# A change to a kernel

A Trainium2 kernel in raw Bass. Each change is traced through the code before it is run; then its result is given, and at the end why.

## The inputs

From the reference program:

~~~python
D_MODEL = 1024
BATCH = 1
SEQ = 512
DEPTH = 2
D_MIX = D_MODEL
POOL_WINDOWS = (2, 4, 8, 16)
POOL_GROUPS = len(POOL_WINDOWS)
POOL_WIDTH = D_MIX // 4
POOL_CH = POOL_WIDTH // POOL_GROUPS
SG_HEADS = 4
SG_WIDTH = D_MIX // 4
SG_DIM = SG_WIDTH // SG_HEADS
SG_CHUNK = 128
MLA_HEADS = 8
MLA_WIDTH = D_MIX - POOL_WIDTH - SG_WIDTH
V_DIM = MLA_WIDTH // MLA_HEADS
QK_NOPE = 64
QK_ROPE = 32
Q_LORA = D_MODEL // 4
KV_LORA = D_MODEL // 8
ROPE_THETA = 10000.0
Q_BLOCK = 128
ATTN_SCALE = (QK_NOPE + QK_ROPE) ** -0.5
IN_SPLITS = (POOL_WIDTH,
             POOL_WIDTH + SG_WIDTH,
             POOL_WIDTH + 2 * SG_WIDTH,
             POOL_WIDTH + 2 * SG_WIDTH + Q_LORA,
             POOL_WIDTH + 2 * SG_WIDTH + Q_LORA + KV_LORA)
N_IN = POOL_WIDTH + 2 * SG_WIDTH + Q_LORA + KV_LORA + QK_ROPE
N_EXPERTS = 64
TOP_K = 8
N_EXPERT_GROUPS = 8
TOPK_GROUPS = 4
EXPERT_FF = D_MODEL // 4
SHARED_FF = EXPERT_FF
ROUTED_SCALE = 2.5
EXPERT_BLOCK = 128
EPS = 1e-6
~~~

The reference program's inputs, by name, type and shape:

~~~text
x: float32 [1, 512, 1024]
c: float32 [1, 1024]
positions: int32 [1, 512]
w_ada: float32 [2, 1024, 6144]
b_ada: float32 [2, 6144]
w_in: float32 [2, 1024, 1184]
w_pool: float32 [2, 4, 64, 64]
pool_scale: float32 [2, 256]
w_spatial: float32 [2, 4, 128, 128]
b_spatial: float32 [2, 4, 128]
g_q: float32 [2, 256]
w_uq: float32 [2, 256, 768]
g_kv: float32 [2, 128]
w_ukv: float32 [2, 128, 1024]
w_out: float32 [2, 1024, 1024]
w_router: float32 [2, 1024, 64]
router_bias: float32 [2, 64]
w_gate: float32 [2, 64, 1024, 256]
w_up: float32 [2, 64, 1024, 256]
w_down: float32 [2, 64, 256, 1024]
ws_gate: float32 [2, 1024, 256]
ws_up: float32 [2, 1024, 256]
ws_down: float32 [2, 256, 1024]
final_gain: float32 [1024]
~~~

## The kernel

This version passes the check below. Parts that the changes do not touch are left out, as marked.

~~~python
from contextlib import ExitStack
import numpy as np
import concourse.bass as bass
from concourse import mybir
ALU = mybir.AluOpType
ACT = mybir.ActivationFunctionType
AX = mybir.AxisListType.X
F32 = mybir.dt.float32
F32R = mybir.dt.float32r
BF16 = mybir.dt.bfloat16
I32 = mybir.dt.int32
U32 = mybir.dt.uint32
P = 128
D = 1024
DC = D // P
T = 512
TJ = T // P
# ... lines 18 to 27 left out
E, TOPK, NG, PER_G, TOPG = 64, 8, 8, 8, 4
FF = 256
EPS = 1e-6
LANE = P // 2
GROUPS = E // 4
# ... lines 33 to 44 left out
def lay_constants():
# ... lines 46 to 55 left out
    put("ident", np.eye(P))
# ... lines 57 to 61 left out
    for g, w in enumerate(WINDOWS):
# ... lines 63 to 93 left out
def wait(eng, sem, value):
    if isinstance(value, int) and value <= 0:
        return
    eng.wait_ge(sem, value)
class Step:
    def __init__(self, half, par, kind, col, order, side=0, spare=False, down=(0, 0)):
        self.n, self.half, self.par = half * 2 + par, half, par
        self.kind, self.col, self.order, self.side, self.spare = kind, col, order, side, spare
        self.down_at, self.down_load = down
def group_steps(half, par, col, singles, pairs, downs):
    at = [(half + (par + i) // 2, (par + i) % 2) for i in range(3)]
    return [Step(*at[0], "one", col, singles * 2, 0, down=downs[0]), Step(*at[1], "one", col + 1, singles * 2 + 1, 1, down=downs[1]),
            Step(*at[2], "two", col + 2, pairs)]
def trunk(nc, ins, out, scratch):
# ... lines 108 to 110 left out
    with stack:
# ... lines 112 to 115 left out
        def sem(name):
            return stack.enter_context(nc.semaphore(name))
# ... lines 118 to 125 left out
        ident, ones = cst("ident"), cst("ones")
# ... lines 127 to 131 left out
        hT, hT_r = sb_both(stack, "hT", [P, DC, T])
# ... lines 133 to 138 left out
        bank = [stack.enter_context(nc.psum_tensor(f"bank{i}", [P, 512], F32)) for i in range(8)]
# ... lines 140 to 164 left out
        with start_block as block:
            @block.sync
            def _(sp):
                sp.dma_start(hT[:, 0, :].bitcast(I32), positions.to_broadcast([P, T])).then_inc(s_start, 16)
# ... lines 169 to 177 left out
            def _(dve):
# ... lines 179 to 184 left out
                link(dve.tensor_copy(identb[:], ident))
                link(dve.tensor_copy(causalb[:], cst("causal")))
                ang, turns, red = hT[:, 1, :], hT[:, 2, :], hT[:, 3, :]
                link(dve.tensor_copy(red, hT[:, 0, :].bitcast(I32)))
# ... lines 189 to 252 left out
def mixer(nc, ins, l, v):
    const, cst, x, mod, cos, sin, h, hT, mixT, stat, bank, dram = (
        v[k] for k in "const cst x mod cos sin h hT mixT stat bank dram".split())
    ident, ones, identb, causalb = v["ident"], v["ones"], v["identb"], v["causalb"]
# ... lines 257 to 259 left out
    with ExitStack() as stack:
        def sb(name, shape, dt=F32):
            return stack.enter_context(nc.sbuf_tensor(name, shape, dt))
# ... lines 263 to 293 left out
        v_att = hT[:, 0:4, :].rearrange("p j (h d) -> p j h d", h=HEADS)
        probs = h[:].rearrange("p a (b n) -> p (a b) n", b=2)
        probsT = hT[:, 4:8, :]
# ... lines 297 to 331 left out
        with nc.Block() as block:
            @block.sync
            def _(sp):
# ... lines 335 to 343 left out
                for g, cols in enumerate((slice(COL_CQ, NIN), slice(0, COL_CQ))):
# ... lines 345 to 368 left out
            def _(pool):
# ... lines 370 to 375 left out
                for n, c in enumerate(CHUNKS):
# ... lines 377 to 391 left out
            def _(act):
# ... lines 393 to 428 left out
                for j in range(TJ):
                    act.wait_ge(s_vatt, j + 1)
                    act.activation(hT[:, j, :], bank[4 + j % 2][:], ACT.Copy).then_inc(s_vatte, 1)
# ... lines 432 to 497 left out
            def _(dve):
# ... lines 499 to 527 left out
                def turned_lo(j):
                    dve.wait_ge(s_hT_hi, j + 1)
                    for b in range(2):
                        i = dve.tensor_tensor(hT_r[:, 4 * b:4 * b + 4, j * P:j * P + P], bank[2 * j + b][:].rearrange("p (c t) -> p c t", c=4),
                                              hT_hi[b][:, :, j * P:j * P + P].bitcast(F32), ALU.subtract)
                    i.then_inc(s_hT, 1)
                for j in range(TJ):
                    normed(j)
                for j in range(TJ):
                    turned_lo(j)
                for n, c in enumerate(CHUNKS):
# ... lines 539 to 632 left out
            def _(pe):
# ... lines 634 to 637 left out
                for j in range(TJ):
                    pe.wait_ge(s_h, j + 1)
                    for c in range(DC):
                        i = pe.transpose(bank[2 * j + c // 4][:, (c % 4) * P:(c % 4) * P + P], h[:, j % 2, c:D:DC], ident)
                    i.then_inc(s_hTps, 1)
                def product(to, left, right, passes=((0, 0), (1, 0), (0, 1))):
                    for n, c in enumerate(CHUNKS):
# ... lines 645 to 666 left out
                for b, col in enumerate((COL_CQ, COL_CQ + P, COL_CKV)):
# ... lines 668 to 670 left out
                for b, col in enumerate((COL_CQ, COL_CQ + P, COL_CKV)):
# ... lines 672 to 687 left out
                for hd in range(SGH):
                    i = pe.transpose(bank[7][:, hd * P:hd * P + P], w_sp[:, hd, :], ident)
# ... lines 690 to 692 left out
                for m in range(2):
                    if m == 1:
                        pe.wait_ge(s_kpe, 1)
                    for j in range(TJ):
                        for gg in range(2):
                            g = 2 * m + gg
                            dst = bank[2 + m][64 * gg:64 * gg + 64, j * P:j * P + P]
                            kind = 0 if j == 0 else 1
                            i = pe.matmul(dst, a_sb[:, j, g * 64:g * 64 + 64], const[:, at + (g * 3 + kind) * P:at + (g * 3 + kind + 1) * P],
# ... lines 702 to 719 left out
                for m in range(2):
                    pe.wait_ge(s_biased, m + 1)
                    for j in range(TJ):
                        i = pe.transpose(bank[m][:, j * P:j * P + P], gated[:, j, 2 * m:2 * m + 2, :].rearrange("p h d -> p (h d)"), ident)
# ... lines 724 to 748 left out
                def turn(n):
                    i = n % TJ
                    pe.wait_ge(s_prob, n + 1)
                    wait(pe, s_PTe, n)
                    for k in range(i + 1):
                        ins_ = pe.transpose(bank[5][:, k * P:k * P + P], probs[:, n % 4, k * P:k * P + P], ident)
                    ins_.then_inc(s_PT, 1)
# ... lines 756 to 764 left out
                for n in range(N_SOFT + 2):
# ... lines 766 to 769 left out
                    if n >= 2:
                        turn(n - 2)
# ... lines 772 to 798 left out
def experts(nc, ins, l, v):
    cst, x, mod, h, hT, mixT, stat, bank, dram = (v[k] for k in "cst x mod h hT mixT stat bank dram".split())
    ident, ones, cum_pairs = v["ident"], v["ones"], v["cum_pairs"]
    h2_dram, y_dram, gathered_dma, scattered_dma = v["h2_dram"], v["y_dram"], v["gathered_dma"], v["scattered_dma"]
    SHIFT2, SCALE2, GATE2 = 3, 4, 5
    with ExitStack() as stack:
        def sb(name, shape, dt=F32):
            return stack.enter_context(nc.sbuf_tensor(name, shape, dt))
# ... lines 807 to 810 left out
        raw_gu = [sb(f"raw_gu{i}", [P, 2, DC, FF]) for i in range(2)]
        raw_d = [sb(f"raw_d{i}", [P, 2, D]) for i in range(2)] + [x[:, 0:2, :]]
        pair_gu = [hT[:].rearrange("p a n -> p (a n)").rearrange("p (k c f) -> p k c f", k=2, c=DC),
# ... lines 814 to 824 left out
        with ExitStack() as early:
            def sbe(name, shape):
                return early.enter_context(nc.sbuf_tensor(name, shape, F32))
            ws_g, ws_u, ws_d = sbe("ws_g", [P, DC, FF]), sbe("ws_u", [P, DC, FF]), sbe("ws_d", [P, 2, D])
# ... lines 829 to 835 left out
            act_sT, act_s, sil_s = sbe("act_sT", [P, 2, P]), sbe("act_s", [P, TJ, FF]), sbe("sil_s", [P, FF])
        both_hi = [v["sb_both"](stack, f"w_hi{n}", [P, 4, 2, FF]) for n in "ab"]
        hi_d, hi_d_r = v["sb_both"](stack, "w_hid", [P, 2, D])
        w_hi = [t for _, t in both_hi] + [hi_d_r]
        both_lo = [v["sb_both"](stack, f"w_lo{n}", [P, 4, 2, FF]) for n in "ab"]
# ... lines 841 to 849 left out
        act_b, sil_b = mod[:, SCALE2, 512:512 + FF], mod[:, SCALE2, 512 + FF:1024]
# ... lines 851 to 854 left out
        s_logit, s_score, s_M, s_MT, s_MTe, s_ranks, s_ranked = (sem(n) for n in "s_logit s_score s_M s_MT s_MTe s_ranks s_ranked".split())
        s_count, s_nb, s_cum, s_cume, s_tab, s_table = (sem(n) for n in "s_count s_nb s_cum s_cume s_tab s_table".split())
        s_sgu, s_ssil, s_sact, s_sT, s_sTe, s_sdown, s_sx = (sem(n) for n in "s_sgu s_ssil s_sact s_sT s_sTe s_sdown s_sx".split())
        y_part = [plain[:].rearrange("p c g f -> p (c g f)").rearrange("p (k n) -> p k n", k=2) for plain, _ in both_hi + both_lo]
        room = [raw_gu[0][:].rearrange("p g c f -> p (g c f)"), raw_gu[1][:].rearrange("p g c f -> p (g c f)"), hT[:].rearrange("p a n -> p (a n)")]
# ... lines 860 to 870 left out
        s_gu_half, s_gu, s_down, s_turn, s_list, s_actT = (sem(n) for n in "s_gu_half s_gu s_down s_turn s_list s_actT".split())
        s_hb_hi, s_hb_lo, s_sil, s_act, s_aT_hi, s_aT_lo = (sem(n) for n in "s_hb_hi s_hb_lo s_sil s_act s_aT_hi s_aT_lo".split())
        s_yout, s_sel, s_gidx, s_sidx, s_gathered, s_scattered = (sem(n) for n in "s_yout s_sel s_gidx s_sidx s_gathered s_scattered".split())
        y_in = [sem(f"y_in{k}") for k in range(4)]
        s_xout = sem("s_xout")
        s_ysum, s_square = sem("s_ysum"), sem("s_square")
        x_rows = v["x_dram"].rearrange("(j p) n -> p j n", p=P)
        h2_rows = h2_dram.rearrange("(j p) n -> p j n", p=P)
        y_rows = y_dram.rearrange("(k j p) n -> p k j n", p=P, j=TJ)
        wg, wu, wd = ins["w_gate"], ins["w_up"], ins["w_down"]
        bank_s = [bank[4], bank[6]]
        bank_g, bank_t, bank_y, bank_a, bank_l = bank[0:2], bank[2:4], bank[4:6], bank[6], bank[7]
        def expert_of(eng, col):
# ... lines 884 to 889 stand in the diff
            def spare(i):
                return [Step(i + 1, 1, "one", first + i * 2, i * 2 + 2, 0, True, (0, i + 2)),
                        Step(i + 2, 0, "one", first + i * 2 + 1, i * 2 + 3, 1, True, (1, i))]
            def group(g, half, par):
                return group_steps(half, par, g * 4 + (FIRST - 4), more + g, g, ((0, more + g + 1), (2, g - 1)))
            return more, spare, group
        def each_spare(eng, more, visit):
            with eng.Fori(0, RUNS) as run:
                with eng.If(run * RUN < more):
                    with eng.Fori(0, RUN) as k:
                        with eng.If(run * RUN + k < more):
                            visit(run * RUN + k)
        def downs(s, prev, next_, closed):
            if s.kind == "one":
                return [s] if prev is not None and prev.kind == "one" else []
            return [] if closed else [next_]
        def steps(eng, step):
            more, spare, group = spares(eng)
            def go(todo, then, prev, closed):
                known = todo + then + [None, None]
                for i, s in enumerate(todo):
                    step(s, known[i - 1] if i else prev, known[i + 1], known[i + 2], closed and i == len(todo) - 1)
            go(begin(), spare(0), None, True)
# ... lines 913 to 924 left out
        with nc.Block() as block:
            @block.sync
            def _(sp):
                sp.dma_start(w_router[:], dram("w_router", l).rearrange("o (p c) e -> p (o c) e", c=DC)).then_inc(s_w, 16)
                sp.dma_start(bias[:], dram("router_bias", l).to_broadcast([P, E])).then_inc(s_w, 16)
                sp.dma_start(ws_g[:], dram("ws_gate", l).rearrange("o (p c) f -> p (o c) f", c=DC)).then_inc(d_ws, 16)
                sp.dma_start(ws_u[:], dram("ws_up", l).rearrange("o (p c) f -> p (o c) f", c=DC)).then_inc(d_ws, 16)
                sp.dma_start(ws_d[:], dram("ws_down", l).rearrange("o (p c) n -> p (o c) n", c=2)).then_inc(d_ws, 16)
                def leading(s, k):
                    at = (bass.ds(l, 1), slice(s.side, s.side + 1))
                    if k == 0:
                        for i, w in enumerate((wg, wu)):
# ... lines 937 to 939 left out
                one, two, both = begin()
                leading(one, 0)
                leading(one, 1)
# ... lines 943 to 947 left out
                def load_one(s, k, sooner=0):
                    at = (bass.ds(l, 1), bass.ds(expert_of(sp, s.col), 1))
                    if k == 0:
                        wait(sp, lo[1], s.order - 1)
                        for i, w in enumerate((wg, wu)):
                            sp.dma_start(raw_gu[s.side][:, i], w[at].rearrange("a b (p c) f -> p (a b c) f", c=DC)).then_inc(raw_gu_in[s.side], 16)
                    else:
                        wait(sp, lo[2], s.order - sooner)
                        if s.down_at == 1:
                            sp.wait_ge(s_down, begin()[2].n + 1)
                        if s.down_at == 2:
                            sp.wait_ge(d_x_away, 16)
                        sp.dma_start(raw_d[s.down_at][:], wd[at].rearrange("a b (p c) n -> p (a b c) n", c=2)).then_inc(raw_d_in[s.down_at], 16)
                def load_two(s, last, i, k):
                    at = (bass.ds(l, 1), bass.ds(expert_of(sp, s.col + i), 1))
                    if k == 0:
                        if last is None and i == 0:
                            sp.wait_ge(s_sgu, TJ)
                        elif last is None:
                            sp.wait_ge(s_h, TJ)
                        else:
                            sp.wait_ge(s_gu, last.n + 1)
                        for j, w in enumerate((wg, wu)):
                            sp.dma_start(pair_gu[i][:, j], w[at].rearrange("a b (p c) f -> p (a b c) f", c=DC)).then_inc(pair_gu_in[i], 16)
                    else:
                        if last is None:
                            sp.wait_ge(s_hTps, TJ)
                            sp.wait_ge(s_h2, 16 * TJ)
                        else:
                            sp.wait_ge(s_down, last.n + 1)
                        sp.dma_start(pair_d[i][:], wd[at].rearrange("a b (p c) n -> p (a b c) n", c=2)).then_inc(pair_d_in[i], 16)
                more, spare, group = spares(sp)
                def load_rest(two, both, last, after):
                    load_two(both, last, 0, 0)
                    if last is not None:
                        load_two(both, last, 1, 0)
                    load_one(two, 1, 0 if last is None else 1)
                    if after is not None:
                        load_one(after[0], 0)
                    if last is not None:
                        load_two(both, last, 0, 1)
                        load_two(both, last, 1, 1)
                    if after is not None:
                        load_one(after[1], 0)
                        load_one(after[0], 1, 0 if last is None else 1)
                def load_group(g, upto, last):
                    load_rest(*group(g, *upto)[1:], last, None if isinstance(g, int) and g + 1 == GROUPS else group(g + 1, 0, 0))
                def load_spare(i):
                    load_one(spare(i)[1], 1, 1)
                    load_one(spare(i + 1)[0], 0)
                    load_one(spare(i + 1)[0], 1, 1)
                    load_one(spare(i + 1)[1], 0)
                load_two(both, None, 1, 0)
# ... lines 1001 to 1015 left out
                last = group(GROUPS - 1, half + 1, 1)
                with sp.If(l < DEPTH - 1):
# ... lines 1018 to 1020 left out
                    for i in range(2):
                        sp.wait_ge(lo[1], last[i].order + 1)
                        piece(2 * i)
                        piece(2 * i + 1)
                    sp.wait_ge(lo[2], last[1].order + 1)
                    sp.dma_start(coming_row, ins["b_ada"][DEPTH - 1:DEPTH, 0:4 * 512]).then_inc(d_coming_row, 16)
                    sp.wait_ge(s_gu, last[2].n + 1)
                    piece(4)
                    piece(5)
                    sp.wait_ge(s_down, last[1].n + 1)
                    piece(6)
                    piece(7)
                sp.wait_ge(lo[2], last[1].order + 1)
# ... lines 1034 to 1039 left out
            def _(pool):
# ... lines 1041 to 1046 left out
                def by_rows(s, move):
                    rows = pool.value_load(block_rows[0:1, bass.ds(s.col if s.kind == "one" else s.col + 1, 1)], min_val=0, max_val=T)
# ... lines 1049 to 1057 left out
                    halve(MOVED if s.kind == "one" else MOVED[3:])
# ... lines 1059 to 1080 left out
                gather(begin()[0])
                gather(begin()[1])
                gathered(begin()[0])
                def step(s, prev, next_, after, closed):
                    if next_ is not None:
                        gathered(next_)
                    if after is not None:
                        gather(after)
                    if isinstance(s.n, int) and s.n < 2:
# ... lines 1090 to 1092 left out
                    if prev is not None:
                        scatter(prev)
                    if closed:
                        scatter(s)
                end = steps(pool, step)
                scattered(end, 0)
                scattered(end, 1)
                pool.reg_add(cum_pairs, cum_pairs, pool.to_reg(end))
            @block.scalar
            def _(act):
                for j in range(TJ):
                    act.wait_ge(s_hTps, j + 1)
                    for b in range(2):
                        i = act.activation(hT[:, 4 * b:4 * b + 4, j * P:j * P + P],
                                           bank[2 * (j % 2) + b][:].rearrange("p (c t) -> p c t", c=4), ACT.Copy)
# ... lines 1108 to 1117 stand in the diff
                    act.activation(act_sT[:], bank[5][:, 0:2 * P].rearrange("p (c t) -> p c t", c=2), ACT.Copy).then_inc(s_sTe, 1)
                def part_hi(k, s):
                    if k < 2:
                        act.wait_ge(raw_gu_in[s.side], (s.order - s.side) * 16 + 32)
                        act.activation(w_hi[k][:].rearrange("p c g f -> p g c f"), raw_gu[s.side][:, :, 4 * k:4 * k + 4, :], ACT.Copy).then_inc(hi[k], 1)
                    else:
                        act.wait_ge(raw_d_in[s.down_at], s.down_load * 16 + 16)
                        act.activation(w_hi[2][:], raw_d[s.down_at][:], ACT.Copy).then_inc(hi[2], 1)
                def turned(s):
                    act.wait_ge(s_turn, s.n + 1)
                    wait(act, s_gu, s.n)
                    for b in range(2):
                        i = act.activation((hbT_hi if s.kind == "one" else hbT)[:, 4 * b:4 * b + 4, :],
                                           bank_t[b][:].rearrange("p (c t) -> p c t", c=4), ACT.Copy)
                    i.then_inc(s_hb_hi, 1)
                def y_out(s):
                    act.wait_ge(s_down, s.n + 1)
                    act.wait_ge(s_scattered, s.n + 1)
# ... lines 1136 to 1148 stand in the diff
                    if alone:
                        part_hi(2, s)
                    if split:
                        if s.kind == "one":
                            act.wait_ge(s_gu_half, s.order + 1)
                            part_hi(0, next_)
                    if s.kind == "one" and prev is None and not closed:
                        act.wait_ge(s_gu_half, s.order + 1)
                        part_hi(2, s)
                    act.wait_ge(s_gu, s.n + 1)
                    wait(act, s_act, s.n)
                    act.activation(sil_b, bank_g[s.par][:, 0:FF], ACT.Silu).then_inc(s_sil, 1)
                    if split and s.kind == "one":
                        part_hi(1, next_)
                    if split and s.kind == "two":
# ... lines 1164 to 1169 stand in the diff
                        y_out(prev)
                    for one in downs(s, prev, next_, closed):
                        part_hi(2, one)
                    act.wait_ge(s_actT, s.n + 1)
                    act.activation((actT_hi if s.kind == "one" else actT)[:], bank_a[:, 0:2 * P].rearrange("p (c t) -> p c t", c=2), ACT.Copy).then_inc(s_aT_hi, 1)
                    if alone:
                        turned(next_)
                    if closed:
                        y_out(s)
                steps(act, step)
                with act.If(l < DEPTH - 1):
                    v["first_out"](act, s_first).then_inc(s_moved, 1)
                    act.wait_ge(s_moved, 1)
# ... lines 1183 to 1188 left out
            def _(dve):
# ... lines 1190 to 1198 left out
                def shared_act(j):
                    dve.wait_ge(s_ssil, j + 1)
                    dve.tensor_tensor(act_s[:, j, :], bank[j % 2][:, FF:2 * FF], sil_s[:], ALU.mult).then_inc(s_sact, 1)
                def shared_sum(j):
                    for b in range(2):
                        dve.wait_ge(s_sdown, 2 * j + b + 1)
                        link(dve.tensor_tensor(shared_y[:, b, :], bank_s[b][:], mod[:, GATE2, 512 * b:512 * b + 512], ALU.mult))
                        dve.tensor_tensor(x[:, j, 512 * b:512 * b + 512], x[:, j, 512 * b:512 * b + 512], shared_y[:, b, :], ALU.add).then_inc(s_sx, 1)
                score, sel_score, junk, chosen, weight, left = (rt[:, k] for k in range(6))
# ... lines 1208 to 1233 left out
                    return a.rearrange("p (q o) -> p q o", o=1).to_broadcast([P, TJ * NG, PER_G])
                flat = [a.rearrange("p j (g e) -> p (j g) e", g=NG) for a in (sel_score, left)]
                link(dve.tensor_tensor(flat[0], flat[0], spread(small[:, 32:64]), ALU.mult))
                link(dve.tensor_tensor(flat[0], flat[0], spread(small[:, 0:32]), ALU.add))
                for j in range(TJ):
                    link(dve.max(top[:, j, :], sel_score[:, j, :]))
                    i = dve.match_replace(out=left[:, j, :], in_to_replace=top[:, j, :], in_values=sel_score[:, j, :], imm_value=TAKEN)
                link(i)
                dve.tensor_scalar(chosen, left, (TAKEN + MASKED) / 2, None, ALU.is_lt).then_inc(s_M, 1)
                dve.wait_ge(s_M, 1)
                link(dve.tensor_tensor(weight, score, chosen, ALU.mult))
                link(dve.tensor_reduce(small[:, 0:TJ], weight, AX, ALU.add))
                link(dve.reciprocal(small[:, 4:8], small[:, 0:TJ]))
# ... lines 1247 to 1253 stand in the diff
                dve.tensor_scalar(key, n_, float(E), cst("tie", E), ALU.mult, ALU.add)
                link(dve.scalar_tensor_tensor(out=cnt[0:E, 1, 0:E], in0=bank[5][0:E, 320:320 + E], scalar=float(E), in1=cst("ties", E), op0=ALU.mult, op1=ALU.add))
                link(dve.tensor_scalar(cnt[0:E, 2, 0:E], cnt[0:E, 1, 0:E], key, None, ALU.is_gt))
                link(dve.tensor_reduce(pos, cnt[0:E, 2, 0:E], AX, ALU.add))
                link(dve.tensor_scalar(wide, pos, float(E // 2), float(LANE), ALU.is_lt, ALU.mult))
                link(dve.scalar_tensor_tensor(out=over, in0=n_, scalar=-float(LANE), in1=wide, op0=ALU.add, op1=ALU.subtract))
                link(dve.tensor_scalar(small[0:E, 8:12], cst("steps", E), over, None, ALU.is_lt))
                dve.tensor_reduce(small[0:E, 12:13], small[0:E, 8:12], AX, ALU.add).then_inc(s_nb, 1)
                dve.tensor_scalar(cnt[0:E, 1, 0:NTAB], cst("place", E), pos, None, ALU.is_equal)
                dve.wait_ge(s_nb, 1)
                dve.wait_ge(s_MT, 1)
                dve.tensor_copy(chosenT[0:E], bank[7][0:E, :].rearrange("p (j t) -> p j t", j=TJ)).then_inc(s_MTe, 1)
                dve.wait_ge(s_cum, 1)
# ... lines 1267 to 1274 left out
                for j in range(TJ):
                    link(dve.tensor_tensor(junk[:, j, :], bank[6][:, j * E:j * E + E], chosen[:, j, :], ALU.mult))
                link(dve.tensor_scalar(left, chosen, -NO_SLOT, NO_SLOT, ALU.mult, ALU.add))
# ... lines 1278 to 1291 left out
                for j in range(TJ):
                    dve.tensor_scalar(meta[:, j, :, 1], bank[4][:, j * E:j * E + E], float(T), cst("token")[:, j:j + 1], ALU.mult, ALU.add)
                    i = dve.tensor_scalar(meta[:, j, :, 0], chosen[:, j, :], 0.0, cst("token")[:, j:j + 1], ALU.mult, ALU.add)
                i.then_inc(s_table, 1)
                def select(s):
                    of = [expert_of(dve, s.col + k) for k in range(1 if s.kind == "one" else 2)]
                    wait(dve, s_list, s.n)
                    def match(e, at, by):
                        to, n = sel[:, :, at], at.stop - at.start
                        slots = cst("slots")[:, 0:n].unsqueeze(1).to_broadcast([P, TJ, n])
                        ranks = rank[:, bass.ds(e, 1), :].rearrange("p e j -> p (e j)").unsqueeze(2).to_broadcast([P, TJ, n])
                        if by is None:
                            return dve.tensor_tensor(to, slots, ranks, ALU.is_equal)
                        return dve.scalar_tensor_tensor(out=to, in0=slots, scalar=by, in1=ranks, op0=ALU.add, op1=ALU.is_equal)
                    if s.kind == "one":
                        match(of[0], slice(0, P), rank_off[:, bass.ds(s.col, 1)] if s.spare else None).then_inc(s_sel, 1)
                    else:
                        match(of[0], slice(0, LANE), None)
                        match(of[1], slice(LANE, P), None).then_inc(s_sel, 1)
                def listing(s):
                    dve.wait_ge(s_list, s.n + 1)
                    wait(dve, s_gathered, s.n - 1)
                    for at, k in ((slice(0, P), 0),) if s.kind == "one" else ((slice(0, LANE), 0), (slice(LANE, P), 3)):
                        dve.tensor_copy(listed[at, bass.ds(s.col, 1), :].rearrange("p b k -> p (b k)"), bank_l[at, k:k + 3])
                        i = dve.tensor_scalar(gidx[s.par][at], bank_l[at, k:k + 1], NO_SLOT, None, ALU.add)
                    i.then_inc(s_gidx, 1)
                def part_lo(k, s):
                    dve.wait_ge(hi[k], s.order + 1)
                    if k < 2:
                        dve.tensor_tensor(w_lo[k][:].rearrange("p c g f -> p g c f"), raw_gu[s.side][:, :, 4 * k:4 * k + 4, :],
                                          w_hi[k][:].bitcast(F32).rearrange("p c g f -> p g c f"), ALU.subtract).then_inc(lo[k], 1)
                    else:
                        dve.tensor_tensor(w_lo[2][:], raw_d[s.down_at][:], w_hi[2][:].bitcast(F32), ALU.subtract).then_inc(lo[2], 1)
                def turned_lo(s):
                    dve.wait_ge(s_hb_hi, s.n + 1)
                    for b in range(2):
                        i = dve.tensor_tensor(hbT_lo[:, 4 * b:4 * b + 4, :], bank_t[b][:].rearrange("p (c t) -> p c t", c=4),
# ... lines 1329 to 1345 stand in the diff
                    if after is not None:
                        select(after)
                    if alone:
                        part_lo(2, s)
                    if split and s.kind == "one":
                        part_lo(0, next_)
                    if s.kind == "one" and prev is None and not closed:
                        part_lo(2, s)
                    if after is not None:
                        listing(after)
                    dve.wait_ge(s_sil, s.n + 1)
                    wait(dve, s_actT, s.n)
                    dve.wait_ge(s_gidx, s.n + 1)
                    dve.scalar_tensor_tensor(out=act_b, in0=bank_g[s.par][:, FF:2 * FF], scalar=listed[:, bass.ds(s.col, 1), 2],
                                             in1=sil_b, op0=ALU.mult, op1=ALU.mult).then_inc(s_act, 1)
                    def act_lo():
                        dve.wait_ge(s_aT_hi, s.n + 1)
                        dve.tensor_tensor(actT_lo[:], bank_a[:, 0:2 * P].rearrange("p (c t) -> p c t", c=2), actT_hi[:].bitcast(F32), ALU.subtract).then_inc(s_aT_lo, 1)
                    if alone:
                        act_lo()
                    if split:
# ... lines 1367 to 1373 stand in the diff
                        act_lo()
                    dve.wait_ge(s_scattered, s.n + 1)
                    dve.tensor_scalar(sidx[s.par][:], listed[:, bass.ds(s.col, 1), 1], NO_SLOT, None, ALU.add).then_inc(s_sidx, 1)
                steps(dve, step)
                dve.wait_ge(d_x_back, 16)
                for j in range(TJ):
                    for k in range(4):
                        part = y_part[k]
                        dve.wait_ge(y_in[k], 16 * (j + 1))
                        if k == 0:
                            dve.tensor_tensor(yb[0], part[:, 0], part[:, 1], ALU.add).then_inc(s_ysum, 1)
                        else:
                            link(dve.tensor_tensor(yb[0], yb[0], part[:, 0], ALU.add))
# ... lines 1387 to 1392 left out
            def _(pe):
                def turn_tokens(j):
                    pe.wait_ge(s_h, j + 1)
                    wait(pe, s_hT, j - 1)
                    for c in range(DC):
                        i = pe.transpose(bank[2 * (j % 2) + c // 4][:, (c % 4) * P:(c % 4) * P + P], h2[j][:, c:D:DC], ident)
                    i.then_inc(s_hTps, 1)
                def logits(j):
                    pe.wait_ge(s_hT, j + 1)
                    for c in range(DC):
                        i = pe.matmul(bank[4][:, j * E:j * E + E], hT[:, c, j * P:j * P + P], w_router[:, c, :], start=c == 0, stop=c == DC - 1)
                    return i
                turn_tokens(0)
                pe.wait_ge(s_w, 32)
                for j in range(1, TJ):
# ... lines 1408 to 1419 stand in the diff
                    for c in range(2):
                        i = pe.transpose(bank[5][:, c * P:c * P + P], act_s[:, j, c:FF:2], ident)
                    i.then_inc(s_sT, 1)
                    pe.wait_ge(s_sTe, j + 1)
                    for b in range(2):
                        wait(pe, s_sx, 2 * (j - 1) + b + 1)
                        for c in range(2):
                            i = pe.matmul(bank_s[b][:], act_sT[:, c, :], ws_d[:, c, 512 * b:512 * b + 512], start=c == 0, stop=c == 1)
# ... lines 1428 to 1434 stand in the diff
                    pe.matmul(bank[5][0:E, 256:257], chosen[:, j, :], ones[:, 0:1], start=j == 0, stop=j == TJ - 1)
# ... lines 1436 to 1451 stand in the diff
                    i = pe.matmul(bank[4][:, j * E:j * E + E], chosenT[0:E, j, :], cst("before", E)[:, 0:E], start=True, stop=True)
                i.then_inc(s_ranks, 1)
                pe.wait_ge(s_cume, 1)
                pe.matmul(bank[7][0:1, 0:NTAB], cst("which", E), cnt[0:E, 1, 0:NTAB], start=True, stop=True)
# ... lines 1456 to 1462 stand in the diff
                    wait(pe, s_gidx, s.n)
                    for k, e in enumerate(experts_):
                        for j in range(TJ):
                            i = pe.matmul(bank_l[:, 3 * k:3 * k + 3], sel[:, j, :], meta[:, j, bass.ds(e, 1), :].rearrange("p e k -> p (e k)"), start=j == 0, stop=j == TJ - 1)
                    i.then_inc(s_list, 1)
                def turn(s):
                    pe.wait_ge(s_gathered, s.n + 1)
                    for c in range(DC):
                        i = pe.transpose(bank_t[c // 4][:, (c % 4) * P:(c % 4) * P + P], hb[s.par][:, c:D:DC], ident)
                    i.then_inc(s_turn, 1)
                def product(dst, a_hi, a_lo, b_hi, b_lo, first, last):
                    pe.matmul(dst, a_hi, b_hi, start=first, stop=False)
                    pe.matmul(dst, a_hi, b_lo, start=False, stop=False)
                    return pe.matmul(dst, a_lo, b_hi, start=False, stop=last)
                lanes = slice(0, LANE), slice(LANE, P)
                def gate_up(s):
                    wait(pe, s_act, s.n - 1)
                    if s.kind == "one":
# ... lines 1481 to 1488 left out
                    else:
# ... lines 1490 to 1492 left out
                        for c in range(DC):
                            for k, lane in enumerate(lanes):
                                i = pe.matmul(bank_g[s.par][lane, :], hbT[:, c, lane], pair_gu[k][:, :, c, :], start=c == 0, stop=c == DC - 1)
                        i.then_inc(s_gu, 1)
                def down(s):
                    wait(pe, s_yout, s.n)
                    if s.kind == "one":
# ... lines 1500 to 1505 left out
                    else:
                        pe.wait_ge(s_aT_hi, s.n + 1)
                        for k in range(2):
                            pe.wait_ge(pair_d_in[k], s.order * 16 + 16)
                        for b in range(2):
                            for c in range(2):
                                for k, lane in enumerate(lanes):
                                    i = pe.matmul(bank_y[b][lane, :], actT[:, c, lane], pair_d[k][:, c, 512 * b:512 * b + 512], start=c == 0, stop=c == 1)
                    i.then_inc(s_down, 1)
                def turn_act(s):
                    pe.wait_ge(s_act, s.n + 1)
                    pe.wait_ge(s_sx, 2 * TJ)
                    for c in range(2):
                        i = pe.transpose(bank_a[:, c * P:c * P + P], act_b[:, c:FF:2], ident)
# ... lines 1520 to 1537 stand in the diff
                    if closed:
                        down(s)
                steps(pe, step)
                with pe.If(l < DEPTH - 1):
                    pe.wait_ge(d_coming_row, 16)
                    v["first_pieces"](pe, coming, coming_row, d_coming, s_first)
        clear(nc, sems)
_NAMES = ["x", "c", "positions", "w_ada", "b_ada", "w_in", "w_pool", "pool_scale", "w_spatial", "b_spatial", "g_q", "w_uq",
          "g_kv", "w_ukv", "w_out", "w_router", "router_bias", "w_gate", "w_up", "w_down", "ws_gate", "ws_up", "ws_down",
          "final_gain"]
def kernel(**inputs):
    import concourse.bacc as bacc
    from concourse.bass_utils import run_bass_kernel_spmd
# ... lines 1551 to 1553 left out
    ins = {n: nc.dram_tensor(f"in_{n}", a.shape, mybir.dt.from_np(a.dtype), kind="ExternalInput").ap() for n, a in arrays.items()}
    out = nc.dram_tensor("out_0", (1, T, D), F32, kind="ExternalOutput").ap()
    h2_rows = nc.dram_tensor("h2_rows", (T, D), F32, kind="Internal").ap()
    y_rows = nc.dram_tensor("y_rows", (TOPK * T, D), F32, kind="Internal").ap()
    x_rows = nc.dram_tensor("x_rows", (2 * P, D), F32, kind="Internal").ap()
# ... lines 1559 to 1561 left out
~~~

## The check

Each version is built for the chip and then run in the instruction-level simulator with its race detector on. The run must end, and the outputs must be finite and agree with the reference within bounds. A version can fail by a data race, a semaphore race, a deadlock, NaN or inf, wrong values, a read of memory that it has not written, or a refusal by the build. The simulator fills memory that was never written with NaN and refuses most reads of bytes that still belong to an earlier tile.

## Change 1, to the kernel above

~~~diff
--- before.py
+++ after.py
@@ -884,6 +884,8 @@
             return eng.value_load(block_expert[0:1, bass.ds(col, 1)], min_val=0, max_val=E - 1)
         def begin():
             return group_steps(0, 0, 0, 0, 0, ((0, 0), (0, 1)))
+        def opening(s):
+            return isinstance(s.n, int) and s.n == 0
         def spares(eng):
             more = eng.value_load(more_pairs[0:1, 0:1], min_val=0, max_val=MORE)
             first = eng.value_load(more_pairs[0:1, 1:2], min_val=4, max_val=FIRST)
@@ -1108,10 +1110,12 @@
                     i.then_inc(s_hT, 1)
                 act.wait_ge(s_logit, 1)
                 act.activation(rt[:, 0], bank[4][:, 0:TJ * E].rearrange("p (j e) -> p j e", j=TJ), ACT.Sigmoid).then_inc(s_score, 1)
-                for j in range(TJ):
+                def shared_silu(j):
                     act.wait_ge(s_sgu, j + 1)
                     wait(act, s_sact, j)
                     act.activation(sil_s[:], bank[j % 2][:, 0:FF], ACT.Silu).then_inc(s_ssil, 1)
+                shared_silu(0)
+                shared_silu(1)
                 def shared_turned(j):
                     act.wait_ge(s_sT, j + 1)
                     wait(act, s_sdown, 2 * j)
@@ -1136,13 +1140,12 @@
                     for b in range(2):
                         i = act.activation(yb[s.par][:, 512 * b:512 * b + 512], bank_y[b][:], ACT.Copy)
                     i.then_inc(s_yout, 1)
+                part_hi(0, begin()[0])
+                shared_silu(2)
+                part_hi(1, begin()[0])
+                shared_silu(3)
+                turned(begin()[0])
                 shared_turned(0)
-                shared_turned(1)
-                part_hi(0, begin()[0])
-                part_hi(1, begin()[0])
-                turned(begin()[0])
-                shared_turned(2)
-                shared_turned(3)
                 def step(s, prev, next_, after, closed):
                     split = next_ is not None and next_.kind == "one"
                     alone = s.kind == "one" and closed
@@ -1164,6 +1167,9 @@
                         part_hi(0, next_)
                     if next_ is not None and not alone:
                         turned(next_)
+                    if opening(s):
+                        for j in range(1, TJ):
+                            shared_turned(j)
                     if split and s.kind == "two":
                         part_hi(1, next_)
                     if prev is not None:
@@ -1247,7 +1253,6 @@
                 link(dve.tensor_scalar(small[:, 4:8], small[:, 4:8], 2.5, None, ALU.mult))
                 dve.tensor_tensor(meta[:, :, :, 2], weight, small[:, 4:8].unsqueeze(2).to_broadcast([P, TJ, E]), ALU.mult)
                 shared_act(0)
-                shared_act(1)
                 dve.wait_ge(s_count, 1)
                 n_, key, pos, wide, over = (small[0:E, i:i + 1] for i in (14, 16, 17, 18, 19))
                 link(dve.tensor_copy(n_, bank[5][0:E, 256:257]))
@@ -1329,17 +1334,17 @@
                                               hbT_hi[:, 4 * b:4 * b + 4, :].bitcast(F32), ALU.subtract)
                     i.then_inc(s_hb_lo, 1)
                 dve.wait_ge(s_h2, 16 * TJ)
-                for n in range(2):
-                    select(begin()[n])
-                    shared_act(2 + n)
-                    listing(begin()[n])
+                select(begin()[0])
+                shared_act(1)
+                listing(begin()[0])
+                select(begin()[1])
+                listing(begin()[1])
+                part_lo(0, begin()[0])
+                shared_act(2)
+                part_lo(1, begin()[0])
+                shared_act(3)
+                turned_lo(begin()[0])
                 shared_sum(0)
-                part_lo(0, begin()[0])
-                shared_sum(1)
-                part_lo(1, begin()[0])
-                turned_lo(begin()[0])
-                shared_sum(2)
-                shared_sum(3)
                 def step(s, prev, next_, after, closed):
                     split = next_ is not None and next_.kind == "one"
                     alone = s.kind == "one" and closed
@@ -1367,7 +1372,12 @@
                         if s.kind == "two":
                             part_lo(0, next_)
                         turned_lo(next_)
+                        if opening(s):
+                            shared_sum(1)
                         part_lo(1, next_)
+                        if opening(s):
+                            shared_sum(2)
+                            shared_sum(3)
                     for one in downs(s, prev, next_, closed):
                         part_lo(2, one)
                     if s.kind == "one" and not alone:
@@ -1408,12 +1418,14 @@
                     turn_tokens(j)
                     logits(j - 1)
                 logits(TJ - 1).then_inc(s_logit, 1)
+                def shared_half(j, k):
+                    for c in range(DC):
+                        i = pe.matmul(bank[j % 2][:, k * FF:k * FF + FF], hT[:, c, j * P:j * P + P], (ws_g, ws_u)[k][:, c, :], start=c == 0, stop=c == DC - 1)
+                    return i
                 def shared(j):
                     wait(pe, s_sact, j - 1)
-                    for k, w in enumerate((ws_g, ws_u)):
-                        for c in range(DC):
-                            i = pe.matmul(bank[j % 2][:, k * FF:k * FF + FF], hT[:, c, j * P:j * P + P], w[:, c, :], start=c == 0, stop=c == DC - 1)
-                    i.then_inc(s_sgu, 1)
+                    shared_half(j, 0)
+                    shared_half(j, 1).then_inc(s_sgu, 1)
                 def shared_down(j):
                     pe.wait_ge(s_sact, j + 1)
                     wait(pe, s_sTe, j)
@@ -1428,7 +1440,7 @@
                         i.then_inc(s_sdown, 1)
                 pe.wait_ge(d_ws, 48)
                 shared(0)
-                shared(1)
+                shared_half(1, 0)
                 chosen = rt[:, 3]
                 pe.wait_ge(s_M, 1)
                 for j in range(TJ):
@@ -1436,16 +1448,15 @@
                 for j in range(TJ):
                     i = pe.matmul(bank[5][0:E, 320:320 + E], ones[:, 0:E], chosen[:, j, :], start=j == 0, stop=j == TJ - 1)
                 i.then_inc(s_count, 1)
+                for j in range(TJ):
+                    i = pe.transpose(bank[7][0:E, j * P:j * P + P], chosen[:, j, :], ident)
+                i.then_inc(s_MT, 1)
                 for j in range(TJ):
                     for k in range(j + 1):
                         i = pe.matmul(bank[6][:, j * E:j * E + E], cst("before") if k == j else ones, chosen[:, k, :], start=k == 0, stop=k == j)
                 i.then_inc(s_ranks, 1)
-                for j in range(TJ):
-                    i = pe.transpose(bank[7][0:E, j * P:j * P + P], chosen[:, j, :], ident)
-                i.then_inc(s_MT, 1)
                 pe.wait_ge(s_nb, 1)
                 pe.matmul(bank[5][0:E, 257:258], cst("upto", E)[:, 0:E], small[0:E, 12:13], start=True, stop=True).then_inc(s_cum, 1)
-                shared(2)
                 pe.wait_ge(s_MTe, 1)
                 pe.wait_ge(s_score, 1)
                 for j in range(TJ):
@@ -1456,7 +1467,7 @@
                 pe.matmul(bank[7][0:1, P:P + NTAB], small[0:E, 14:15], cnt[0:E, 1, 0:NTAB], start=True, stop=True)
                 pe.matmul(bank[7][:, 2 * P:2 * P + 2 * MORE], cnt[0:E, 0, :], cnt[0:E, 1, 4:FIRST], start=True, stop=True)
                 pe.matmul(bank[7][0:1, 3 * P:3 * P + 1], small[0:E, 12:13], ones[0:E, 0:1], start=True, stop=True).then_inc(s_tab, 1)
-                shared(3)
+                shared_half(1, 1).then_inc(s_sgu, 1)
                 def list_block(s):
                     experts_ = [expert_of(pe, s.col + k) for k in range(1 if s.kind == "one" else 2)]
                     pe.wait_ge(s_sel, s.n + 1)
@@ -1520,18 +1531,20 @@
                     i.then_inc(s_actT, 1)
                 pe.wait_ge(s_table, 1)
                 list_block(begin()[0])
+                list_block(begin()[1])
+                shared(2)
+                shared(3)
+                turn(begin()[0])
                 shared_down(0)
-                list_block(begin()[1])
-                shared_down(1)
-                turn(begin()[0])
-                shared_down(2)
-                shared_down(3)
                 def step(s, prev, next_, after, closed):
                     gate_up(s)
                     if after is not None:
                         list_block(after)
                     if next_ is not None:
                         turn(next_)
+                    if opening(s):
+                        for j in range(1, TJ):
+                            shared_down(j)
                     if prev is not None:
                         down(prev)
                     turn_act(s)
~~~

### Trace

1. The diff, hunk by hunk.
- `opening(s)`: true only for a step with integer `n` 0.
- ACT: `shared_silu(j)` (banks 0/1, `sil_s`, `s_ssil`) keeps j = 0, 1 early. Silu 2 and 3 now stand between `part_hi(0)`, `part_hi(1)` and `turned`, followed by `shared_turned(0)`.
- ACT step: `shared_turned(1..3)` move into step 0, after `turned(next_)`.
- DVE: `shared_act(1)` moves behind `select(begin()[0])`. `shared_act(2)` and `(3)` go after `part_lo(0)` and `part_lo(1)`. `shared_sum(1..3)` move into step 0.
- PE: `shared` is split into `shared_half(j, k)`. Transposes into bank 7 (`s_MT`) go before the ranks in bank 6. `shared(2)` and `shared(3)` move after both `list_block` calls. `shared_down(1..3)` move into step 0 after `turn(next_)`.

2. The split of `shared(1)`. `shared_half(1, 0)` writes bank 1 columns 0:256 with `start=c == 0`. `shared_half(1, 1)` later writes 256:512 and also starts a group. Its first matmul clears the written bits of the bank, but the first group is complete and its data stays. ACT reads bank 1 only after `act.wait_ge(s_sgu, 2)`, and the second half posts that value. `s_sgu` still counts 1, 2, 3, 4, so this split is sound.

3. Can the router chain stall? PE swaps `s_MT` and `s_ranks`. DVE waits `s_nb`, then `s_MT`, and posts `s_MTe`. PE waits `s_nb`, writes `s_cum`, then waits `s_MTe`. DVE's remaining printed waits are met by earlier PE work. The bank 7 transposes precede both the `chosenT` copy and the later table matmuls, which stand behind `s_MTe`. The order holds.

4. Opening order for deadlock. DVE runs select 0, act 1, listing 0, select 1, listing 1, part_lo 0, act 2, part_lo 1, act 3, turned_lo 0. `shared_act(1)` needs `s_ssil` 2, hence `s_sgu` 2, which PE posts before `pe.wait_ge(s_table, 1)`. `list_block(1)` needs `s_sel` 2 and `s_gidx` 1, and DVE gives both. `shared(2)` needs `s_sact` 1 and `shared(3)` needs 2. ACT's silu 2 needs `s_sgu` 3, which PE reaches without any later ACT work. `turn(begin()[0])` needs `s_gathered` 1, from the Pool after listing 0 and listing 1. No cycle appears.

5. Step 0 for deadlock. PE's `shared_down(1)` needs `s_sact` 2 and `s_sTe` 1, and DVE sum 0 frees its output banks. ACT reaches `shared_turned(1)` after `turned(next_)`, whose `s_turn` 2 PE posted before `shared_down(1)`. DVE reaches `shared_sum(1)` after `turned_lo(next_)`, fed by that ACT work. PE's `turn_act` waits for `s_sx` 8, which arrives before DVE's `act_lo` waits for `s_aT_hi`. SP's load into `hT` waits for `s_sgu` 4, now later but reachable. No cycle among printed waits.

6. Does `gate_up(0)` overwrite bank 0 before shared act 2 has read it? Its printed wait is `wait(pe, s_act, -1)`, no wait at all. The old cover, `shared_down(3)` with `s_sact` 4, is gone. The `lo` operand needs `s_hb_lo` 1, which DVE posts in `turned_lo`, after `shared_act(3)`; strict FIFO on DVE covers the read. The waits of the "one" branch are left out, but its operands require that data. This one rests on the operand.

7. Which SBUF bytes do the moved parts share? `ws_g`, `ws_u` and `ws_d` come from `sbe`, inside `with ExitStack() as early:`. That block closes before `both_hi = [v["sb_both"](stack, f"w_hi{n}", ...)]`. A tensor is freed when its context exits, so the next allocations start where the first early tensor started. Sizes per partition: `ws_g` is 8·256·4 = 8192 bytes, `ws_u` 8192, `ws_d` 2·1024·4 = 8192. `w_hia` is 4·2·256·4 = 8192, `w_hib` 8192, `w_hid` 8192. So, allocated in order, `w_hi[0]` lies on `ws_g`, `w_hi[1]` on `ws_u` and `w_hi[2]` on `ws_d`. The body of `sb_both` is left out.

8. What ordered those bytes before? Old ACT ran `shared_turned(0)`, `shared_turned(1)`, then `part_hi(0)`. `shared_turned(1)` waits for `s_sT` 2, which PE posts after `shared(3)`, so every read of `ws_g` and `ws_u` had ended. `part_hi(2)` in step 0 waits for `s_gu_half` 1, which came after `shared_down(3)`, so `ws_d` was dead too. The old order fits this overlay exactly.

9. What orders them now? ACT runs silu 0, silu 1, then `part_hi(0, begin()[0])`, whose only wait is `raw_gu_in[0]` at 32, a leading DMA. It writes `w_hi[0][:]`, 8192 bytes. PE's `shared(2)` and `shared(3)` read `ws_g[:, c, :]` after both list blocks, and neither waits for ACT's `hi[0]`; nor does ACT wait for `s_sgu` 3 or 4 before that write. The two engines have nothing between them here. Silu 2 needs `s_sgu` 3, but stands after `part_hi(0)`. Then `part_hi(1)` writes over `ws_u` after `s_sgu` 3 only, while `shared(3)` reads `ws_u` until `s_sgu` 4. This too is unordered.

10. The same test on `ws_d`. In step 0, ACT's `part_hi(2, s)` waits for `s_gu_half` 1, posted in `gate_up(0)`. PE's `shared_down(1..3)` now come after `gate_up(0)` and read `ws_d`. ACT writes `w_hi[2]` before those reads. It is a third write that comes too early.

11. Might `part_lo` also touch `act_s` or `sil_s`? These lie after tensors at lines 829 to 835, which are left out, so their offset cannot be formed. No finding is taken from there.

12. Would it be wrong data rather than a race first? The values could be wrong as well, but the unordered write and read exist on every schedule, and the race detector is on. Forecast: the moves keep PSUM and the semaphores in order but lose the implied order between the shared expert's weights and the split expert weights laid over them. The first failure should be an ACT write of `w_hi[0]` against a PE read of `ws_g`. The remaining doubt is whether the allocator and the unseen `sb_both` really reuse the closed `early` bytes.

Verdict before the run: it fails with a data race (chance of passing: 13 in 100).

### Result

The version read memory that it had not written, or went out of bounds.

~~~text
RuntimeError: Attempt to read data for sbuf tensor ws_g (id: 64) accessed memory that's potentially conflicting with
  - w_hia_r (line 113, 
~~~

## Trying a fix

Steps 9 and 10 found this. The message, cut after "line 113", names `ws_g`, read by `shared_half`, and `w_hia_r`, written by `part_hi(0)`. Opening splits need `s_sgu` at 4; `part_hi(2)` needs `s_sdown` at 8, with `part_lo(2)` moved too, or `shared_sum` deadlocks.

~~~diff
--- before.py
+++ after.py
@@ -1141,4 +1141,5 @@
                         i = act.activation(yb[s.par][:, 512 * b:512 * b + 512], bank_y[b][:], ACT.Copy)
                     i.then_inc(s_yout, 1)
+                act.wait_ge(s_sgu, TJ)
                 part_hi(0, begin()[0])
                 shared_silu(2)
@@ -1156,5 +1157,5 @@
                             act.wait_ge(s_gu_half, s.order + 1)
                             part_hi(0, next_)
-                    if s.kind == "one" and prev is None and not closed:
+                    if s.kind == "one" and prev is None and not closed and not opening(s):
                         act.wait_ge(s_gu_half, s.order + 1)
                         part_hi(2, s)
@@ -1171,4 +1172,6 @@
                         for j in range(1, TJ):
                             shared_turned(j)
+                        act.wait_ge(s_sdown, 2 * TJ)
+                        part_hi(2, s)
                     if split and s.kind == "two":
                         part_hi(1, next_)
@@ -1355,5 +1358,5 @@
                     if split and s.kind == "one":
                         part_lo(0, next_)
-                    if s.kind == "one" and prev is None and not closed:
+                    if s.kind == "one" and prev is None and not closed and not opening(s):
                         part_lo(2, s)
                     if after is not None:
@@ -1379,4 +1382,6 @@
                             shared_sum(2)
                             shared_sum(3)
+                        if opening(s):
+                            part_lo(2, s)
                     for one in downs(s, prev, next_, closed):
                         part_lo(2, one)
~~~

`s_sgu` 4 ends all reads of `ws_g` and `ws_u`; it needs only `s_sact` 2, so silu 2 and 3 are not in a cycle. `s_sdown` 8 ends those of `ws_d`, `act_s` and `act_sT`, and the DVE now reaches `shared_sum(3)` without `hi[2]`. SP's wait on `lo[2]` holds back only later DMAs. The remaining risk is `sil_s`, whose left-out neighbours may lie under a tensor written in the opening. A pass is likely. Chance of passing: 77 in 100.

The patched version passed the check.

The run confirms that the added waits and the moved `part_hi(2, s)` and `part_lo(2, s)` end the fault without a deadlock (not run on a chip); no hunk was tested alone. It is a cure. `part_hi(0)` no longer overlaps `shared(2)` and `shared(3)`. The message shows only the pair of `ws_g` and `w_hia_r`. That `ws_u` and `ws_d` lie under `w_hi[1]` and `w_hi[2]` rests on the layout of step 7, with the body of `sb_both` left out. "it needs only `s_sact` 2" is false: `s_sgu` 4 also needs `s_table` 1 and `s_sel` 2.

## Why change 1 failed

The rule that decides comes from the message and the stated check: most reads through a tensor whose bytes now hold another tensor's data are refused. Before the change, `shared_turned(1)` stood ahead of the opening splits and needed `s_sT` 2, posted after `shared(3)`.

A chip would be harmed (not run): the Trainium skill's architecture overview says engines run in parallel and synchronize only through semaphores, so PE could multiply by overwritten weights.

The trace in hindsight. Steps 7 to 10 reached the cause; step 12 chose the wrong class. It weighed only a race against wrong values and assumed that the race detector speaks first. The check also refuses most reads of bytes holding another tensor's data, and this overlay gives one memory two names. The printed order already favoured that: `part_hi(0, begin()[0])` follows `shared_silu(1)` at once, while PE must finish two `list_block` calls, with `listing(begin()[0])` between them, before it reads `ws_g` in `shared(2)`. The write therefore likely lands first.

Step 6 closed on a weak ground. It used `s_hb_lo`, yet `product` begins with `pe.matmul(dst, a_hi, b_hi, start=first, stop=False)`, whose operands include no low part of the tokens. The firmer cover is on ACT: `turned(begin()[0])` follows `shared_silu(3)`, which waits for `s_sact` 3, so `shared_act(2)` has finished with bank 0 before `s_hb_hi` is posted. The patched version keeps that order.

The further faults of steps 9 and 10, on `ws_u` and `ws_d`, are both closed in the patched version.

To carry over. When reads of tensors from a closed allocation scope are moved later, or writes to what is laid over them are moved earlier, check that each such write is ordered after the last read of the bytes it covers; where the overlay has another name, expect the simulator's refused read as well as its race report.
